# A change to a kernel

A Trainium2 kernel in raw Bass. Each change is traced through the code before it is run; then its result is given, and at the end why.

## The inputs

From the reference program:

~~~python
D_MODEL = 1024
BATCH = 1
SEQ = 256
DEPTH = 1
DEC_BATCH = 8
DEC_SEQ = 1
PAST_LEN = 256
PAGE_SIZE = 128
HEAD_DIM = 64
N_HEADS = D_MODEL // HEAD_DIM
ATTN_WIDTH = N_HEADS * HEAD_DIM
ROT_DIM = HEAD_DIM // 4
ROPE_THETA = 500000.0
MOBA_BLOCK = 256
MOBA_TOPK = 3
Q_CHUNK = 64
SSM_HEAD_DIM = 64
SSM_WIDTH = D_MODEL
SSM_HEADS = SSM_WIDTH // SSM_HEAD_DIM
SSM_GROUPS = 2
D_STATE = 128
CONV_W = 4
SSD_CHUNK = 128
CONV_DIM = SSM_WIDTH + 2 * SSM_GROUPS * D_STATE
MIX_WIDTH = ATTN_WIDTH + SSM_WIDTH
IN_COLS = 3 * ATTN_WIDTH + SSM_WIDTH + CONV_DIM + SSM_HEADS
PEER_HEADS = 8
PEER_NKEYS = 128
PEER_EXPERTS = PEER_NKEYS * PEER_NKEYS
PEER_QDIM = 256
PEER_TOPK = 16
PEER_CHUNK = 256
EPS = 1e-6
NEG_INF = -1e30
kernel_name = 'hybrid_moba_ssd_peer_step'
~~~

The reference program's inputs, by name, type and shape:

~~~text
x_prompt: float32 [1, 256, 1024]
x_sample: float32 [8, 1, 1024]
cache_k: float32 [1, 20, 128, 16, 64]
cache_v: float32 [1, 20, 128, 16, 64]
page_table: int32 [8, 2]
state_conv: float32 [1, 8, 3, 1536]
state_ssm: float32 [1, 8, 16, 64, 128]
g_mix: float32 [1, 1024]
w_in: float32 [1, 1024, 5648]
conv_w: float32 [1, 4, 1536]
conv_b: float32 [1, 1536]
dt_bias: float32 [1, 16]
a_log: float32 [1, 16]
d_skip: float32 [1, 16]
g_attn: float32 [1, 1024]
g_ssd: float32 [1, 1024]
w_out: float32 [1, 2048, 1024]
g_ffn: float32 [1, 1024]
peer_wq: float32 [1, 1024, 2048]
peer_keys: float32 [1, 8, 2, 128, 128]
peer_u: float32 [1, 16384, 1024]
peer_v: float32 [1, 16384, 1024]
g_final: float32 [1024]
~~~

## The kernel

This version passes the check below. Parts that the changes do not touch are left out, as marked.

~~~python
import math
from contextlib import ExitStack
import numpy as np
import concourse.bass as bass
from concourse import mybir
ALU = mybir.AluOpType
ACT = mybir.ActivationFunctionType
F32 = mybir.dt.float32
F32R = mybir.dt.float32r
BF16 = mybir.dt.bfloat16
U32 = mybir.dt.uint32
I32 = mybir.dt.int32
AX_X = mybir.AxisListType.X
P = 128
D = 1024
KD = D // P
TP = 256
NB = 8
NT = TP + NB
TT = TP // P
TILES = TT + 1
HD = 64
NH = 16
PAST = 256
PAGE = 128
NPG = PAST // PAGE
ROT = HD // 4
GROUPS = 2
CONV_W = 4
CONV_CH = 12
# ... lines 31 to 33 left out
PROJ = 4 * KD + CONV_CH
MIXC = 2 * KD
PH = 8
NKEY = 128
TOPK = 16
RING = 4
HS, NS = 4, 6
N_IN, N_OUT, N_Q = PROJ, KD * MIXC // KD, 2 * PH
EPS = 1e-6
SCALE = HD ** -0.5
NEG = -1e30
GRP = 4
NG = NKEY // GRP
PIECE = 4 * P
RAW = 8
# ... lines 49 to 55 stand in the diff
C_SWAP = C_LAST
C_HM = C_CM + P
C_SB = C_HM + NH
C_ALL = C_SB + NB
(P_GMIX, P_CW, P_CB, P_DSK, P_GAT, P_GSSD, P_GFFN, P_GFIN, P_DTB, P_ALOG) = np.cumsum(
    [0, KD, CONV_CH * CONV_W, CONV_CH, KD, KD, KD, KD, KD, 1]).tolist()
P_ALL = P_ALOG + 1
def constants():
# ... lines 64 to 66 left out
    half = ROT // 2
# ... lines 68 to 90 left out
def build(nc, t):
    ctx = ExitStack()
    with ctx:
        def sb(name, shape, dt=F32, where=ctx):
            return where.enter_context(nc.sbuf_tensor(name, shape, dt))
        def ps(name, where, shape=(P, 512)):
            return where.enter_context(nc.psum_tensor(name, list(shape), F32))
        stage_sems = []
        def sem(name):
            stage_sems.append(nc.alloc_semaphore(name=name))
            return stage_sems[-1]
# ... lines 102 to 108 left out
        par = sb("par", [P, P_ALL])
        ring = sb("ring", [P, RING, KD, P])
        res = sb("res", [P, KD, NT])
        rffn = sb("rffn", [P, NT])
        ig = sb("ig", [P, 3, NT])
        ident = cst[:, C_ID:C_ID + P]
        ones = cst[:, C_ONE:C_ONE + P]
# ... lines 116 to 120 left out
            def link(*ins):
                for x in ins:
                    x.then_inc(s, 1)
                n[0] += len(ins)
                eng.wait_ge(s, n[0])
# ... lines 126 to 128 left out
            def link(*ins):
                for x in ins:
                    x.then_inc(s, 1)
                n[0] += len(ins)
                eng.wait_ge(s, base + n[0])
            return link
        def opened(eng, *sems):
            for s in sems:
                eng.sem_inc(s, 1)
# ... lines 138 to 166 left out
        row = sb("row", [NH, 2, TP], where=st)
# ... lines 168 to 176 left out
        def part(flat, at, *shape):
            n = math.prod(shape)
            names = "abcde"[:len(shape)]
            flat = flat[:, at:at + n]
            if len(shape) == 1:
                return flat
            return flat.rearrange(f"p ({' '.join(names)}) -> p {' '.join(names)}", **dict(zip(names[1:], shape[1:])))
# ... lines 184 to 189 left out
        spot = 2 * GROUPS * NB * P
# ... lines 191 to 218 left out
        outs = [0]
        def store(eng, dst, src, n=1):
            outs[0] += n
            return eng.dma_start(dst, src).then_inc(out_done, 16)
# ... lines 223 to 235 left out
        rows, x_turned, bcd, x_copied, xw_ready, d_ready, eb_ready, e_ready, w_ready, hb_ready, h0_copied, h1_done, y_ready, y_done = map(
            sem, ("rows", "x_turned", "bcd", "x_copied", "xw_ready", "d_ready", "eb_ready", "e_ready", "w_ready", "hb_ready",
                  "h0_copied", "h1_done", "y_ready", "y_done"))
# ... lines 239 to 252 left out
        CT = [CONV_CH - 4 + n for n in range(4)] + list(range(KD))
        N_PAGES = 2 * NB * NPG
        with nc.Block() as block:
            @block.sync
            def _(sp):
# ... lines 258 to 272 left out
                def page(n):
# ... lines 274 to 276 left out
                    at = sp.value_load(ptab[0:1, b * NPG + g:b * NPG + g + 1], min_val=0, max_val=t["n_pool"] - 1)
# ... lines 278 to 592 left out
            def _(act):
# ... lines 594 to 603 left out
                def copy(i):
                    at = CT[i] if i < CONV_CH else (Q0, K0, V0, Z0)[(i - CONV_CH) % 4] + (i - CONV_CH) // 4
                    act.wait_ge(ring_used[i % RING], i // RING + 2)
                    nc.scalar.copy(proj[:, at, :], pj[i % 2][:, 0:NT]).then_inc(pj_copied, 1)
# ... lines 608 to 690 left out
                def sample_exps(b):
                    act.wait_ge(max6, b + 1)
                    nc.scalar.activation(p6[:, b], (swb, yb)[b % 2][0:NH, 0:PAST], ACT.Exp, bias=s6[:, 2, b:b + 1], scale=SCALE,
                                         accum_out=s6[:, 3, b:b + 1])
# ... lines 695 to 722 left out
            def _(dve):
# ... lines 724 to 729 left out
                def link(*ins):
                    for x in ins:
                        n = mark(x)
                    dve.wait_ge(own, n)
# ... lines 734 to 792 left out
                for k in range(TT):
                    last = acs[:, (k + 1) * P - 1:(k + 1) * P]
# ... lines 795 to 810 left out
                for k in range(TT):
                    at = k * GROUPS * P
# ... lines 813 to 819 left out
                def head_rows(c):
                    if c:
                        dve.wait_ge(bcd, c)
                    for j in range(2):
                        at = C_ID + 2 * c + j
                        ins = nc.vector.tensor_scalar(row[:, j], acs[:], cst[0:NH, at:at + 1], None, ALU.mult)
                    ins.then_inc(rows, 1)
                def ssd_in(c):
# ... lines 828 to 830 left out
                    for k in range(TT):
                        te = tokh[:, k, 2, 2 * c:2 * c + 2].unsqueeze(2).broadcast_to([P, 2, HD])
                        ins = nc.vector.tensor_tensor(xw[:, k].rearrange("p (j f) -> p j f", j=2),
# ... lines 834 to 836 left out
                    for j in range(2):
                        for k in range(TT):
                            ins = nc.vector.tensor_scalar(dec[:, j, k * P:(k + 1) * P], bcp[:, j * TP + k * P:j * TP + (k + 1) * P],
                                                          tokh[:, k, 0, 2 * c + j:2 * c + j + 1], 0.0, ALU.subtract, ALU.min)
                    ins.then_inc(d_ready, 1)
                def ssd_weights(c):
                    g = c * GROUPS // KD
                    for j in range(2):
# ... lines 845 to 850 left out
                        ins = nc.vector.tensor_tensor(cs[:, j], eb[:, j], proj[:, C0 + g, P:TP], ALU.mult)
                    ins.then_inc(w_ready, 1)
                def ssd_state(c):
                    dve.wait_ge(h0_copied, c + 1)
                    for j in range(2):
                        f = slice(j * HD, (j + 1) * HD)
                        ins = nc.vector.scalar_tensor_tensor(out=h1[:, c, f], in0=h0[:, f], scalar=eb[:, j, P - 1:P],
# ... lines 858 to 860 left out
                def ssd_out(c):
                    dve.wait_ge(y_ready, c + 1)
                    for j in range(2):
                        r = slice(j * HD, (j + 1) * HD)
                        ins = nc.vector.scalar_tensor_tensor(out=mix[r, c + KD, 0:TP], in0=proj[r, c + X0, 0:TP],
# ... lines 866 to 877 left out
                def rope(c, n):
                    at = (Q0, K0)[n] + c
# ... lines 880 to 882 left out
                    first = mark(nc.vector.tensor_tensor(tmp[:, 0], proj[:, at, :], rope_c, ALU.mult))
# ... lines 884 to 887 left out
                def masked(c):
                    at = []
# ... lines 890 to 1005 left out
                for d in range(KD):
                    i = N_IN + 6 + d if d < 6 else N_IN + 2 * d + 1
                    dve.wait_ge(ring_used[i % RING], i // RING + 2)
                    nc.vector.tensor_tensor(res[:, d, :], res[:, d, :], out_bank[d][:, 0:NT], ALU.add).then_inc(res_done, 1)
                dve.wait_ge(res_done, KD)
        st.close()
        recycle()
        N_U = NPIECE // 2
# ... lines 1014 to 1035 stand in the diff
                    return flat
                return flat.rearrange(f"p ({' '.join(names)}) -> p {' '.join(names)}", **dict(zip(names[1:], shape[1:])))
            xn = view(KD, NT)
# ... lines 1039 to 1049 left out
            ab = view(2, TT, PH + 1, TOPK).bitcast(U32)
            abf = view(2, TT, PH + 1, TOPK)
            rs = view(TT, PH + 1)
# ... lines 1053 to 1066 stand in the diff
                "scaled", "sq8_done", "sum8", "var8", "root8", "sumt", "srep_done", "roott"))
            (keys_in, cleared, xn_done, x_split, sm_moved, found_done, exp8, sub8, g_done, back, turned8,
# ... lines 1069 to 1082 stand in the diff
                @block.sync
                def _(sp):
                    sp.dma_start(keys, t["keys"]).then_inc(keys_in, 16)
                    with sp.Fori(base + 1, base + N_Q // RING) as i:
                        load_ring(sp, i)
                    for r in range(RAW):
                        sp.wait_ge(ring_used[r // 2], base + N_Q // RING + 1)
                        sp.dma_start(raw[:, r], t["uv"][r]).then_inc(raw_full[r], 16)
                    for b in range(2):
                        sp.wait_ge(sc_copied[b], 4 * N_Q // RING + 1)
                    for h in range(PH):
                        sp.dma_start(scs2[h * NB:(h + 1) * NB], scs[0:NB, 2 * h:2 * h + 2]).then_inc(sm_moved, 16)
                    def stream(first, end):
                        with sp.Fori(first, end) as i:
                            for r in range(RAW):
                                sp.wait_ge(lo_done, i * RAW + (r - RAW + 1))
                                sp.dma_start(raw[:, r], t["uv"][i * RAW + r]).then_inc(raw_full[r], 16)
                    stream(1, R0 // 4 - 1)
                    sp.wait_ge(g_done, 2)
# ... lines 1102 to 1119 stand in the diff
                    def square_sums():
                        pe.wait_ge(sq8_done, KD)
# ... lines 1122 to 1127 stand in the diff
                        for n in range(TT + 1):
                            of = rffn[0:1, n * P:(n + 1) * P] if n < TT else srep[0:1]
                            mm = nc.tensor.matmul(stb[0:of.shape[1], n:n + 1], of, ones[0:1, 0:1], start=True, stop=True)
                        mm.then_inc(sumt, 1)
                    for i in range(N_Q // RING):
                        for kind, s in order:
# ... lines 1134 to 1141 left out
                            else:
# ... lines 1143 to 1146 left out
                                for k in range(TILES):
                                    n = min(P, NT - k * P)
                                    mm = nc.tensor.matmul(scb[b][0:n, k * P:(k + 1) * P], qst[:, s, k * P:k * P + n],
                                                          keys[:, i * RING + s, :], start=True, stop=True)
                                mm.then_inc(sc_ready[b], 1)
                            if i == 0 and (kind, s) == ("q", 1):
# ... lines 1153 to 1160 stand in the diff
                            r = 2 * j + a
                            pe.wait_ge(hi_done, turn * RAW + (r + 1))
                            for n, (m, x) in enumerate(((0, 0), (0, 1), (1, 0))):
                                if m == 1:
                                    pe.wait_ge(lo_done, turn * RAW + (r + 1))
# ... lines 1166 to 1169 left out
                            mm.then_inc(used, 1)
                    def route(m):
                        if m >= 2:
                            pe.wait_ge(g_kept, m - 1)
                        pe.wait_ge(g_b, m + 1)
                        for j in range(TG):
# ... lines 1176 to 1196 stand in the diff
                        for j in range(4):
                            up(i, j)
                    pe.wait_ge(found_done, 4)
                    pe.wait_ge(g_done, 2)
                    pe.wait_ge(back, 16 * PH)
                    for n in range(3):
                        if n == 2:
                            pe.wait_ge(ig_done, 1)
# ... lines 1205 to 1208 left out
                                            ).then_inc(turned8, 1)
                    for s in range(LATE):
                        up((R0 + s) // 4, (R0 + s) % 4)
# ... lines 1212 to 1225 stand in the diff
                    def high(piece):
                        r = piece % RAW
                        act.wait_ge(raw_full[r], 16 * (piece // RAW) + 16)
                        if piece >= HL:
                            act.wait_ge(used, piece - HL + 1)
                        nc.scalar.copy(hl[:, r % HL, 0], raw[:, r]).then_inc(hi_done, 1)
                    for k in range(KD):
                        nc.scalar.activation(sq8[:, k], res[:, k], ACT.Square).then_inc(sq8_done, 1)
                    for i in range(N_Q // RING):
                        for kind, s in order:
                            b = s % 2
                            if kind == "q":
                                act.wait_ge(ring_used[s], i + (base + 2))
                                act.wait_ge(sc_ready[b], i * 2 + 1)
                                nc.scalar.copy(qst[:, s], qb[s][:, 0:NT]).then_inc(q_copied[s], 1)
# ... lines 1241 to 1246 stand in the diff
                                    nc.scalar.copy(rtok[0:PH * NB, TT:TT + 1], stb[0:PH * NB, TT:TT + 1]).then_inc(roott, 1)
                            else:
                                act.wait_ge(sc_ready[b], i * 2 + (s // 2 + 2))
                                nc.scalar.copy(scp[:, i * RING + s].rearrange("p t n -> p (t n)"), scb[b][:, 0:TP]
                                               ).then_inc(sc_copied[b], 1)
                                nc.scalar.copy(scs[0:NB, i * RING + s, :], scb[b][0:NB, TP:TP + P]).then_inc(sc_copied[b], 1)
# ... lines 1253 to 1255 left out
                    nc.scalar.copy(akey, iota).then_inc(key_laid, 1)
                    def gelu(row):
                        act.wait_ge(used, 2 * row + 2)
                        src, cut = ub[row % 2], TG * min(max(row - R0, 0), NTG)
                        if row == R0:
# ... lines 1261 to 1268 stand in the diff
                    def keep(m):
                        act.wait_ge(g_out, m + 1)
                        nc.scalar.copy(acts[:, R0 + m + 1:NKEY, m * TG:(m + 1) * TG].rearrange("p c t -> p t c"),
                                       rb[m % 2][:].rearrange("p (t c) -> p t c", t=TG)[:, :, R0 + m + 1:NKEY]).then_inc(g_kept, 1)
# ... lines 1273 to 1281 left out
                    def weighted_high(g, n):
                        if g == 0:
                            act.wait_ge(used, N_U)
                            act.wait_ge(g_out, NTG)
                            act.wait_ge(row_done, LATE - 1)
                        else:
                            act.wait_ge(used, g * RAW + (N_U - RAW))
                        nc.scalar.copy(split[:, g % 2, 2 * n], acts[:, g * GRP + n, :]).then_inc(wg_hi, 1)
                    for n in range(GRP):
                        weighted_high(0, n)
                    for g in range(NG):
                        for n in range(RAW):
                            piece = N_U + HL + g * RAW + n
                            if piece < NPIECE:
# ... lines 1296 to 1307 stand in the diff
                        nc.vector.tensor_scalar(xn[:, k], res[:, k], par[:, P_GFFN + k:P_GFFN + k + 1], None, ALU.mult
                                                ).then_inc(scaled, 1)
                    nc.vector.memset(siu[:, :, :, PH], 0).then_inc(cleared, 1)
# ... lines 1311 to 1313 left out
                    for n in range(BR):
                        w = BW // BR
                        nc.vector.tensor_scalar(bkey[:, n, 0:w], iota[:, 0:w], float(n * w), None, ALU.add).then_inc(cleared, 1)
                    dve.wait_ge(cleared, 4 + BR)
                    nc.vector.tensor_copy(tick[:, 1:2], tick[:, 0:1]).then_inc(x_split, 1)
# ... lines 1319 to 1321 left out
                    nc.vector.reciprocal(rffn[:], rffn[:]).then_inc(var8, 1)
                    def split_x():
                        dve.wait_ge(root8, 1)
                        nc.vector.tensor_copy(srep[0:1].rearrange("p (h b) -> p h b", h=PH), rffn[0:1, TP:NT].unsqueeze(1).broadcast_to([1, PH, NB])
                                              ).then_inc(srep_done, 1)
# ... lines 1327 to 1335 stand in the diff
                        link(*[nc.vector.max_index(idx[:, 0:8], val[:, 0:8], src) for src, spare, val, idx in lanes])
                        link(*[nc.vector.match_replace(spare, val[:, 0:8], src, -3e38) for src, spare, val, idx in lanes])
                        link(*[nc.vector.max(val[:, 8:16], spare) for src, spare, val, idx in lanes])
# ... lines 1339 to 1380 left out
                    nc.vector.reciprocal(rs, rs).then_inc(g_done, 1)
# ... lines 1382 to 1384 left out
                    for n in range(3):
                        dve.wait_ge(turned8, n + 1)
# ... lines 1387 to 1392 stand in the diff
                        ts = slice(m * TG, (m + 1) * TG)
                        nc.vector.tensor_tensor(av[:, m % 2], akey.unsqueeze(1).broadcast_to([P, TG, P]),
                                                ig[:, 1, ts].unsqueeze(2).broadcast_to([P, TG, P]), ALU.is_equal)
                        for j in range(TG):
                            at = m * TG + j
                            hot = nc.vector.tensor_scalar(bv[:, m % 2, j], bkey[:, :, 0:BW // BR], ig[:, 0, at:at + 1],
                                                          ig[:, 2, at:at + 1], ALU.is_equal, ALU.mult)
                        hot.then_inc(g_b, 1)
                    def weigh(m):
                        dve.wait_ge(g_mm, m + 1)
                        dve.wait_ge(gelu_done, R0 + m + 1)
# ... lines 1404 to 1406 left out
                    def finish(row):
                        cut = TG * min(row - R0, NTG)
                        dve.wait_ge(gelu_done, row + 1)
                        dve.wait_ge(g_kept, min(row - R0, NTG))
                        nc.vector.tensor_tensor(acts[:, row, 0:cut], acts[:, row, 0:cut], gtmp[:, row % 2, 0:cut],
                                                ALU.mult).then_inc(row_done, 1)
# ... lines 1413 to 1421 left out
                    def parts(g, p):
                        for s in range(GRP):
# ... lines 1424 to 1453 stand in the diff
    x = {k: np.asarray(v) for k, v in inputs.items()}
    n_pool = x["cache_k"].shape[1]
    col = lambda a: np.ascontiguousarray(a.reshape(-1, P).T)
# ... lines 1457 to 1465 left out
    par = np.zeros((P, P_ALL), np.float32)
    for at, v in ((P_GMIX, col(x["g_mix"][0])), (P_CB, col(x["conv_b"][0])), (P_DSK, col(np.repeat(x["d_skip"][0], HD))),
                  (P_GAT, col(x["g_attn"][0])), (P_GSSD, col(x["g_ssd"][0])), (P_GFFN, col(x["g_ffn"][0])),
                  (P_GFIN, col(x["g_final"])),
                  (P_CW, x["conv_w"][0].T.reshape(CONV_CH, P, CONV_W).transpose(1, 0, 2).reshape(P, -1))):
        par[:, at:at + v.shape[1]] = v
    par[0:NH, P_DTB], par[0:NH, P_ALOG] = x["dt_bias"][0], x["a_log"][0]
    ins = {
# ... lines 1474 to 1477 left out
        "keys": x["peer_keys"][0].reshape(2 * PH, NKEY, P).transpose(2, 0, 1),
        "state_conv": x["state_conv"][0].reshape(NB, CONV_W - 1, CONV_CH, P).transpose(3, 2, 0, 1),
        "state_ssm": x["state_ssm"][0].reshape(NB, KD, P, P).transpose(2, 1, 0, 3),
# ... lines 1481 to 1491 stand in the diff
    arrays = {}
    for name, a in ins.items():
        a = np.ascontiguousarray(a)
        arrays[f"in_{name}"] = a
# ... lines 1496 to 1504 stand in the diff
    conv_p = np.asarray(r["out_conv_p"]).transpose(2, 1, 0).reshape(1, 1, CONV_W - 1, -1)
    conv_s = np.asarray(r["out_conv_s"]).transpose(2, 3, 1, 0).reshape(1, NB, CONV_W - 1, -1)
# ... lines 1507 to 1511 left out
~~~

## The check

Each version is built for the chip and then run in the instruction-level simulator with its race detector on. The run must end, and the outputs must be finite and agree with the reference within bounds. A version can fail by a data race, a semaphore race, a deadlock, NaN or inf, wrong values, a read of memory that it has not written, or a refusal by the build. The simulator fills memory that was never written with NaN and refuses most reads of bytes that still belong to an earlier tile.

## Change 1, to the kernel above

~~~diff
--- before.py
+++ after.py
@@ -49,7 +49,11 @@
 HL = 4
 NPIECE = 2 * NKEY * D // PIECE
 TG = 4
-NTG = NT // TG
+NTG = TP // TG
+GS = 12
+GD = 16
+GX = 28
+LO_V = (3, 7)
 R0 = 60
 BR, BW = 5, 130
 C_ID, C_ONE, C_IOTA, C_LAST, C_ROPC, C_ROPS, C_AM, C_CM = np.cumsum([0, P, P, P, P, NT, NT, 3 * P]).tolist()
@@ -1014,22 +1018,32 @@
         MT = TT * P
         LATE = NKEY - R0
         with ExitStack() as s8:
-            split = sb("split", [P, 2, KD, NT], F32R, where=s8)
-            acts = sb("acts", [P, NKEY, NT], where=s8)
+            split = sb("split", [P, 2, KD, TP], F32R, where=s8)
+            acts = sb("acts", [P, NKEY, TP], where=s8)
             hl = sb("hl", [P, HL, 2, PIECE], F32R, where=s8)
             av = sb("av", [P, 2, TG, P], where=s8)
             bv = sb("bv", [P, 2, TG, BW], where=s8)
             bkey = sb("bkey", [P, BR, BW // BR + 2], where=s8)
-            gtmp = sb("gtmp", [P, 2, NT], where=s8)
+            gtmp = sb("gtmp", [P, 2, TP], where=s8)
             warm = sb("warm", [P, 1], where=s8)
-            sq10, y10 = acts[:, 0:KD], acts[:, KD:2 * KD]
+            xst = sb("xst", [NB, D], where=s8)
+            eidx = sb("eidx", [P, NB], I32, where=s8)
+            hdot = sb("hdot", [P, 2, NB], where=s8)
+            wz = sb("wz", [P, NB, NB], where=s8)
+            ss = sb("ss", [P, TILES, 2], where=s8)
+            rs10 = sb("rs10", [P, TILES], where=s8)
+            head = acts[:].rearrange("p r n -> p (r n)")
+            rows8 = part(head, 0, NB, D)
+            xb, prod = part(head, NB * D, 2, D), part(head, (NB + 2) * D, D)
+            gfin, y10 = part(head, (NB + 3) * D, D), part(head, (NB + 4) * D, TILES, D)
+            sqd = part(head, (NB + 4 + TILES) * D, D)
             tail = acts[:, R0:NKEY].rearrange("p r n -> p (r n)")
             spot = [0]
             def view(*shape):
                 n = math.prod(shape)
                 at = spot[0]
                 spot[0] += n
-                assert spot[0] <= LATE * NT
+                assert spot[0] <= LATE * TP
                 names = "abcde"[:len(shape)]
                 flat = tail[:, at:at + n]
                 if len(shape) == 1:
@@ -1053,14 +1067,14 @@
             tick = view(2)
             rtok = view(TT + 1)
             srep = view(PH * NB)
-            sq8, xs = acts[:, 0:KD], acts[:, KD:2 * KD]
+            sq8, xs = part(head, 0, KD, NT), part(head, KD * NT, KD, NT)
             found = view(3, TT, PH + 1, TOPK)
             fsm = keys[0:NB, 0:3].rearrange("p n (h k) -> p n h k", h=PH)
             raw = ring[:].rearrange("p (a s) k n -> p (a s k n)", a=1).rearrange("p (r n) -> p r n", r=RAW)
             bank = [ps(f"bank{i}", s8) for i in range(8)]
             qb, scb, tb = bank[4:8], bank[2:4], bank[4:6]
             s8b, stb = bank[0], bank[1]
-            ub, rb, vb = bank[0:2], bank[2:4], bank[4:8]
+            ub, rb, acc, smp = bank[0:2], bank[2:4], bank[4:8], bank[0:2]
             akey = bank[7][:, 0:P]
             sib = [part(bank[6], 0, 2, PH + 1, TOPK), part(bank[7], P, 2, PH + 1, TOPK)]
             scaled, sq8_done, sum8, var8, root8, sumt, srep_done, roott = map(sem, (
@@ -1069,14 +1083,19 @@
              ig_done, key_laid) = map(sem, (
                  "keys_in", "cleared", "xn_done", "x_split", "sm_moved", "found_done", "exp8", "sub8",
                  "g_done", "back", "turned8", "ig_done", "key_laid"))
-            squared10, sum10, var10, root10, y_done = map(sem, ("squared10", "sum10", "var10", "root10", "y10_done"))
+            (xst_ready, xst_done, eidx_done, dot_done, gelu_s, wz_zero, wz_done, smp_done, gfin_in, acc_done, sq10, var10, root10,
+             y_done, lo_dve, x_kept) = map(sem, (
+                 "xst_ready", "xst_done", "eidx_done", "dot_done", "gelu_s", "wz_zero", "wz_done", "smp_done",
+                 "gfin_in", "acc_done", "sq10", "var10", "root10", "y10_done", "lo_dve", "x_kept"))
             q_copied = [sem(f"q_copied{i}") for i in range(RING)]
             sc_ready = [sem(f"sc_ready{i}") for i in range(2)]
             sc_copied = [sem(f"sc_copied{i}") for i in range(2)]
             raw_full = [sem(f"raw_full{i}") for i in range(RAW)]
-            (hi_done, lo_done, used, gelu_done, g_b, g_mm, g_out, g_kept, row_done, wg_hi, wg_done, acc_done) = map(sem, (
-                "hi_done", "lo_done", "piece_used", "gelu_done", "g_b", "g_mm", "g_out", "g_kept", "row_done", "wg_hi", "wg_done",
-                "acc_done"))
+            (hi_done, lo_done, used, gelu_done, g_b, g_mm, g_out, g_kept, row_done, wg_hi, wg_done) = map(sem, (
+                "hi_done", "lo_done", "piece_used", "gelu_done", "g_b", "g_mm", "g_out", "g_kept", "row_done", "wg_hi", "wg_done"))
+            rows_in = [sem(f"rows_in{b}") for b in range(NB)]
+            x_in8 = [sem(f"x_in8{b}") for b in range(2)]
+            LO_P = [r for r in range(RAW) if r not in LO_V]
             base = (N_IN + N_OUT) // RING
             order = [("q", 0), ("q", 1), ("s", 0), ("q", 2), ("s", 1), ("q", 3), ("s", 2), ("s", 3)]
             with nc.Block() as block:
@@ -1102,18 +1121,74 @@
                     sp.wait_ge(found_done, 4)
                     for h in range(PH):
                         sp.dma_start(fsm[:, :, h], found[h * NB:(h + 1) * NB, :, 0, PH]).then_inc(back, 16)
-                    stream(R0 // 4 - 1, NPIECE // RAW)
-                    for n in range(4):
-                        sp.wait_ge(y_done, 2 * n + 2)
-                        store(sp, t["y_out"][:, 2 * n:2 * n + 2], y10[:, 2 * n:2 * n + 2])
+                    stream(R0 // 4 - 1, N_U // RAW)
+                    def v_piece(g, r):
+                        return t["v_rows"][bass.ds(g * GRP + r // 2, 1)].rearrange("a p n -> p (a n)")[:, r % 2 * (D // 2):(r % 2 + 1) * (D // 2)]
+                    for r in range(RAW):
+                        sp.wait_ge(lo_done, N_U - RAW + r + 1)
+                        sp.dma_start(raw[:, r], v_piece(0, r)).then_inc(raw_full[r], 16)
+                    def v_stream(first, end):
+                        with sp.Fori(first, end) as i:
+                            for r in range(RAW):
+                                if r in LO_V:
+                                    sp.wait_ge(lo_dve, i * len(LO_V) + (LO_V.index(r) + 1 - len(LO_V)))
+                                else:
+                                    sp.wait_ge(lo_done, i * len(LO_P) + (N_U + LO_P.index(r) + 1 - len(LO_P)))
+                                sp.dma_start(raw[:, r], v_piece(i, r)).then_inc(raw_full[r], 16)
+                    sp.wait_ge(xst_done, 2)
+                    sp.dma_start(t["x_rows"], xst[:]).then_inc(x_kept, 16)
+                    v_stream(1, GS + 2)
+                    sp.wait_ge(x_kept, 16)
+                    for b in range(NB):
+                        if b == 0:
+                            sp.wait_ge(wg_done, GRP * GS)
+                            sp.wait_ge(wg_hi, GRP * GS)
+                            sp.dma_start(gfin, t["g_fin"]).then_inc(gfin_in, 16)
+                        if b >= 2:
+                            sp.wait_ge(dot_done, b - 1)
+                        sp.dma_start(xb[:, b % 2], t["x_rows"][b:b + 1].broadcast_to([P, D])).then_inc(x_in8[b % 2], 16)
+                        if b == 1:
+                            v_stream(GS + 2, GD + 2)
+                        if b >= 2:
+                            v_stream(GD + b, GD + b + 1)
+                    v_stream(GD + NB, NG)
+                    for n in range(2 * TT + 2):
+                        k, half = (TT, n) if n < 2 else ((n - 2) // 2, n % 2)
+                        rows = NB if k == TT else P
+                        sp.wait_ge(y_done, n + 1)
+                        store(sp, t["y_out"][k * P:k * P + rows, half * (D // 2):(half + 1) * (D // 2)],
+                              y10[0:rows, k, half * (D // 2):(half + 1) * (D // 2)])
                     sp.wait_ge(out_done, 16 * outs[0])
                 @block.gpsimd
                 def _(pool):
-                    with pool.Fori(0, NPIECE // RAW) as i:
+                    def low(piece, r):
+                        pool.wait_ge(hi_done, piece + 1)
+                        nc.gpsimd.tensor_tensor(hl[:, r % HL, 1], raw[:, r], hl[:, r % HL, 0].bitcast(F32),
+                                                ALU.subtract).then_inc(lo_done, 1)
+                    def v_lows(first, end):
+                        with pool.Fori(first, end) as i:
+                            for r in LO_P:
+                                low(i * RAW + (N_U + r), r)
+                    with pool.Fori(0, N_U // RAW) as i:
                         for r in range(RAW):
-                            pool.wait_ge(hi_done, i * RAW + (r + 1))
-                            nc.gpsimd.tensor_tensor(hl[:, r % HL, 1], raw[:, r], hl[:, r % HL, 0].bitcast(F32),
-                                                    ALU.subtract).then_inc(lo_done, 1)
+                            low(i * RAW + r, r)
+                    v_lows(0, GS)
+                    pool.wait_ge(wg_done, GRP * GS)
+                    pool.wait_ge(wg_hi, GRP * GS)
+                    pool.wait_ge(eidx_done, 1)
+                    for b in range(NB):
+                        nc.gpsimd.indirect_dma_start(rows8[:, b], None, t["u_rows"], bass.IndirectOffsetOnAxis(ap=eidx[:, b:b + 1], axis=0)
+                                                     ).then_inc(rows_in[b], 16)
+                        if b % 4 == 3:
+                            v_lows(GS + b // 4, GS + b // 4 + 1)
+                    v_lows(GS + 2, GD + NB)
+                    for b in range(NB):
+                        pool.wait_ge(dot_done, b + 1)
+                        nc.gpsimd.indirect_dma_start(rows8[:, b], None, t["v_flat"], bass.IndirectOffsetOnAxis(ap=eidx[:, b:b + 1], axis=0)
+                                                     ).then_inc(rows_in[b], 16)
+                        if b % 4 == 3:
+                            v_lows(GD + NB + b // 4, GD + NB + b // 4 + 1)
+                    v_lows(GD + NB + 2, NG)
                 @block.tensor
                 def _(pe):
                     opened(pe, *sc_ready)
@@ -1122,6 +1197,12 @@
                         for k in range(KD):
                             mm = nc.tensor.matmul(s8b[:, 0:NT], ones, sq8[:, k], start=(k == 0), stop=(k == KD - 1))
                         mm.then_inc(sum8, 1)
+                    def turn_samples():
+                        pe.wait_ge(xn_done, 1)
+                        pe.wait_ge(roott, 2)
+                        for k in range(KD):
+                            nc.tensor.transpose(smp[k // 4][0:NB, k % 4 * P:(k % 4 + 1) * P], xs[:, k, TP:NT], ident
+                                                ).then_inc(xst_ready, 1)
                     def scales_by_token():
                         pe.wait_ge(root8, 1)
                         pe.wait_ge(srep_done, 1)
@@ -1153,8 +1234,10 @@
                                 square_sums()
                             if i == 2 and (kind, s) == ("q", 1):
                                 scales_by_token()
+                            if i == 3 and (kind, s) == ("q", 1):
+                                turn_samples()
                     def up(turn, j, wait=True):
-                        out = ub[j % 2][:, 0:NT]
+                        out = ub[j % 2][:, 0:TP]
                         if wait:
                             pe.wait_ge(gelu_done, turn * 4 + (j - 1))
                         for a in range(2):
@@ -1176,21 +1259,44 @@
                             mm = nc.tensor.matmul(rb[m % 2][:, j * P:(j + 1) * P], av[:, m % 2, j], bv[:, m % 2, j, 0:P],
                                                   start=True, stop=True)
                         mm.then_inc(g_mm, 1)
-                    def down(g, p):
-                        pe.wait_ge(wg_done, g * GRP + GRP)
-                        for d in range(KD):
-                            pe.wait_ge(acc_done, g * KD + (d - 3 + 4))
-                            pe.wait_ge(hi_done, g * RAW + (d + 1 + N_U))
-                            out = vb[d % 4][:, 0:NT]
-                            for n, (m, x) in enumerate(((0, 0), (0, 1), (1, 0))):
-                                if m == 1:
-                                    pe.wait_ge(lo_done, g * RAW + (d + 1 + N_U))
-                                for s in range(GRP):
-                                    mm = nc.tensor.matmul(out, hl[:, d % HL, m, s * P:(s + 1) * P], split[:, p, 2 * s + x],
-                                                          start=(s == 0 and n == 0), stop=(s == GRP - 1 and n == 2))
-                            mm.then_inc(used, 1)
+                    def down(g, p, last=False):
+                        for s in range(GRP):
+                            pe.wait_ge(wg_done, g * GRP + (s + 1))
+                            for half in range(2):
+                                r = 2 * s + half
+                                end = last and s == GRP - 1
+                                pe.wait_ge(hi_done, g * RAW + (N_U + r + 1))
+                                for a, m in ((0, 0), (1, 0), (0, 1)):
+                                    if m == 1:
+                                        if r in LO_V:
+                                            pe.wait_ge(lo_dve, g * len(LO_V) + (LO_V.index(r) + 1))
+                                        else:
+                                            pe.wait_ge(lo_done, g * len(LO_P) + (N_U + LO_P.index(r) + 1))
+                                    for k in range(TT):
+                                        mm = nc.tensor.matmul(acc[2 * k + half][:], split[:, p, 2 * s + a, k * P:(k + 1) * P],
+                                                              hl[:, r % HL, m], start=False, stop=(end and m == 1))
+                                        if end and m == 1:
+                                            mm.then_inc(acc_done, 1)
+                                if end:
+                                    continue
+                                mm.then_inc(used, 1)
+                    def residual(out, rows, at):
+                        for k in range(KD):
+                            nc.tensor.matmul(out[k // 4][0:rows, k % 4 * P:(k % 4 + 1) * P], res[:, k, at:at + rows], ident,
+                                             start=(k % 4 == 0), stop=False)
+                    def samples():
+                        pe.wait_ge(gelu_done, NKEY)
+                        residual(smp, NB, TP)
+                        pe.wait_ge(wz_done, 1)
+                        for b in range(NB):
+                            pe.wait_ge(rows_in[b], 32)
+                            for half in range(2):
+                                mm = nc.tensor.matmul(smp[half][0:NB], wz[:, b], rows8[:, b, half * (D // 2):(half + 1) * (D // 2)],
+                                                      start=False, stop=(b == NB - 1))
+                        mm.then_inc(smp_done, 1)
                     pe.wait_ge(x_split, 3)
                     pe.wait_ge(roott, 2)
+                    pe.wait_ge(xst_done, 2)
                     for j in range(4):
                         up(0, j, wait=j > 1)
                     with pe.Fori(1, R0 // 4) as i:
@@ -1212,14 +1318,15 @@
                         if s < NTG:
                             route(s)
                     pe.wait_ge(row_done, LATE - 1)
-                    opened(pe, *[acc_done] * 4)
-                    with pe.Fori(0, NG // 2) as i:
+                    pe.wait_ge(ig_done, 3)
+                    for k in range(TT):
+                        residual(acc[2 * k:2 * k + 2], P, k * P)
+                    with pe.Fori(0, GX // 2) as i:
                         for p in range(2):
                             down(i * 2 + p, p)
-                    for k in range(KD):
-                        pe.wait_ge(squared10, k + 1)
-                        mm = nc.tensor.matmul(rb[0][:, 0:NT], ones, sq10[:, k], start=(k == 0), stop=(k == KD - 1))
-                    mm.then_inc(sum10, 1)
+                    samples()
+                    for g in range(GX, NG):
+                        down(g, g % 2, g == NG - 1)
                 @block.scalar
                 def _(act):
                     opened(act, *q_copied, *sc_copied)
@@ -1241,6 +1348,10 @@
                                 if i == 0 and s == 2:
                                     act.wait_ge(var8, 1)
                                     nc.scalar.activation(rffn[:], rffn[:], ACT.Sqrt).then_inc(root8, 1)
+                                if i == N_Q // RING - 1 and s == 2:
+                                    for half in range(2):
+                                        act.wait_ge(xst_ready, 4 * half + 4)
+                                        nc.scalar.copy(xst[:, half * (D // 2):(half + 1) * (D // 2)], smp[half][0:NB]).then_inc(xst_done, 1)
                                 if i == 2 and s == 2:
                                     act.wait_ge(sumt, 1)
                                     nc.scalar.copy(rtok[:, 0:TT], stb[:, 0:TT]).then_inc(roott, 1)
@@ -1261,8 +1372,8 @@
                             act.wait_ge(ig_done, 3)
                         if row > R0 + 2:
                             act.wait_ge(row_done, row - R0 - 2)
-                        if cut < NT:
-                            ins = nc.scalar.activation(acts[:, row, cut:NT], src[:, cut:NT], ACT.Gelu)
+                        if cut < TP:
+                            ins = nc.scalar.activation(acts[:, row, cut:TP], src[:, cut:TP], ACT.Gelu)
                         if cut:
                             ins = nc.scalar.activation(gtmp[:, row % 2, 0:cut], src[:, 0:cut], ACT.Gelu)
                         ins.then_inc(gelu_done, 1)
@@ -1296,12 +1407,25 @@
                                 high(piece)
                             if n < GRP and g < NG - 1:
                                 weighted_high(g + 1, n)
+                        if g == GD + NB:
+                            act.wait_ge(dot_done, NB)
+                            nc.scalar.activation(hdot[:, 1], hdot[:, 0], ACT.Gelu).then_inc(gelu_s, 1)
                     nc.scalar.activation(warm[:], ones[:, 0:1], ACT.Sqrt)
-                    for d in range(KD):
-                        act.wait_ge(acc_done, (NG - 1) * KD + 4 + d + 1)
-                        nc.scalar.activation(sq10[:, d], res[:, d], ACT.Square).then_inc(squared10, 1)
+                    act.wait_ge(smp_done, 1)
+                    for half in range(2):
+                        nc.scalar.activation(sqd[0:NB, half * (D // 2):(half + 1) * (D // 2)], smp[half][0:NB], ACT.Square,
+                                             accum_out=ss[0:NB, TT, half:half + 1]).then_inc(sq10, 1)
                     act.wait_ge(var10, 1)
-                    nc.scalar.activation(gtmp[:, 0], gtmp[:, 1], ACT.Sqrt).then_inc(root10, 1)
+                    nc.scalar.activation(rs10[0:NB, TT:TT + 1], rs10[0:NB, TT:TT + 1], ACT.Sqrt).then_inc(root10, 1)
+                    act.wait_ge(sq10, 2)
+                    for n, (k, half) in enumerate(((0, 0), (1, 0), (0, 1), (1, 1))):
+                        act.wait_ge(acc_done, n + 1)
+                        nc.scalar.activation(prod[:, 0:D // 2], acc[2 * k + half][:], ACT.Square, accum_out=ss[:, k, half:half + 1]
+                                             ).then_inc(sq10, 1)
+                        act.wait_ge(sq10, n + 3)
+                        if half:
+                            act.wait_ge(var10, k + 2)
+                            nc.scalar.activation(rs10[:, k:k + 1], rs10[:, k:k + 1], ACT.Sqrt).then_inc(root10, 1)
                 @block.vector
                 def _(dve):
                     for k in range(KD):
@@ -1327,9 +1451,9 @@
                         dve.wait_ge(scaled, KD)
                         nc.vector.tensor_tensor(xs, xn, rffn[:].unsqueeze(1).broadcast_to([P, KD, NT]), ALU.mult).then_inc(xn_done, 1)
                         dve.wait_ge(xn_done, 1)
-                        nc.vector.tensor_copy(split[:, 0], xs).then_inc(x_split, 1)
+                        nc.vector.tensor_copy(split[:, 0], xs[:, :, 0:TP]).then_inc(x_split, 1)
                         dve.wait_ge(x_split, 2)
-                        nc.vector.tensor_tensor(split[:, 1], xs, split[:, 0].bitcast(F32), ALU.subtract).then_inc(x_split, 1)
+                        nc.vector.tensor_tensor(split[:, 1], xs[:, :, 0:TP], split[:, 0].bitcast(F32), ALU.subtract).then_inc(x_split, 1)
                     split_x()
                     def top16(lanes):
                         link(*[nc.vector.max(val[:, 0:8], src) for src, spare, val, idx in lanes])
@@ -1387,6 +1511,9 @@
                         nc.vector.tensor_copy(ig[:, n], tb[n % 2][:, 0:NT]).then_inc(ig_done, 1)
                     dve.wait_ge(ig_done, 3)
                     dve.wait_ge(key_laid, 1)
+                    nc.vector.scalar_tensor_tensor(out=eidx[:], in0=ig[:, 0, TP:NT], scalar=float(P), in1=ig[:, 1, TP:NT],
+                                                   op0=ALU.mult, op1=ALU.add).then_inc(eidx_done, 1)
+                    nc.vector.memset(wz[:], 0.0).then_inc(wz_zero, 1)
                     def one_hots(m):
                         if m >= 2:
                             dve.wait_ge(g_mm, m - 1)
@@ -1424,30 +1551,54 @@
                             dve.wait_ge(wg_hi, g * GRP + (s + 1))
                             nc.vector.tensor_tensor(split[:, p, 2 * s + 1], acts[:, g * GRP + s, :], split[:, p, 2 * s].bitcast(F32),
                                                     ALU.subtract).then_inc(wg_done, 1)
-                    def add(g, ds):
-                        for d in ds:
-                            dve.wait_ge(used, g * RAW + (d + 1 + N_U))
-                            nc.vector.tensor_tensor(res[:, d], res[:, d], vb[d % 4][:, 0:NT], ALU.add).then_inc(acc_done, 1)
+                    def low(g, n):
+                        r = LO_V[n]
+                        dve.wait_ge(hi_done, g * RAW + (N_U + r + 1))
+                        nc.vector.tensor_tensor(hl[:, r % HL, 1], raw[:, r], hl[:, r % HL, 0].bitcast(F32), ALU.subtract).then_inc(lo_dve, 1)
+                    def dot(b):
+                        dve.wait_ge(rows_in[b], 16)
+                        dve.wait_ge(x_in8[b % 2], 16 * (b // 2) + 16)
+                        link(nc.vector.tensor_tensor(prod, rows8[:, b], xb[:, b % 2], ALU.mult))
+                        nc.vector.tensor_reduce(hdot[:, 0, b:b + 1], prod, AX_X, ALU.add).then_inc(dot_done, 1)
+                        dve.wait_ge(dot_done, b + 1)
                     dve.wait_ge(row_done, LATE - 1)
                     dve.wait_ge(g_out, NTG)
                     parts(0, 0)
-                    with dve.Fori(0, NG // 2 - 1) as i:
+                    with dve.Fori(0, GD // 2) as i:
                         for p in range(2):
-                            add(i * 2 + p, range(2))
+                            low(i * 2 + p, 0)
                             parts(i * 2 + (p + 1), 1 - p)
-                            add(i * 2 + p, range(2, 8))
-                    add(NG - 2, range(2))
-                    parts(NG - 1, 1)
-                    add(NG - 2, range(2, 8))
-                    add(NG - 1, range(8))
-                    dve.wait_ge(sum10, 1)
-                    link(nc.vector.tensor_scalar(gtmp[:, 1], rb[0][:, 0:NT], 1.0 / D, EPS, ALU.mult, ALU.add))
-                    nc.vector.reciprocal(gtmp[:, 1], gtmp[:, 1]).then_inc(var10, 1)
-                    dve.wait_ge(root10, 1)
-                    dve.wait_ge(acc_done, NG * KD + 4)
-                    for k in range(KD):
-                        nc.vector.scalar_tensor_tensor(out=y10[:, k], in0=res[:, k], scalar=par[:, P_GFIN + k:P_GFIN + k + 1],
-                                                       in1=gtmp[:, 0], op0=ALU.mult, op1=ALU.mult).then_inc(y_done, 1)
+                            low(i * 2 + p, 1)
+                    for g in range(GD, NG):
+                        low(g, 0)
+                        if g < NG - 1:
+                            parts(g + 1, 1 - g % 2)
+                        if GD <= g < GD + NB:
+                            dot(g - GD)
+                        low(g, 1)
+                        if g == GD + NB + 1:
+                            dve.wait_ge(gelu_s, 1)
+                            dve.wait_ge(wz_zero, 1)
+                            nc.vector.tensor_tensor(wz[:].rearrange("p a b -> p (a b)")[:, ::NB + 1], hdot[:, 1], ig[:, 2, TP:NT], ALU.mult
+                                                    ).then_inc(wz_done, 1)
+                    def norm(k, rows, n):
+                        dve.wait_ge(sq10, n)
+                        link(nc.vector.tensor_tensor(rs10[0:rows, k:k + 1], ss[0:rows, k, 0:1], ss[0:rows, k, 1:2], ALU.add))
+                        link(nc.vector.tensor_scalar(rs10[0:rows, k:k + 1], rs10[0:rows, k:k + 1], 1.0 / D, EPS, ALU.mult, ALU.add))
+                        nc.vector.reciprocal(rs10[0:rows, k:k + 1], rs10[0:rows, k:k + 1]).then_inc(var10, 1)
+                    def scale(k, rows, n, out):
+                        dve.wait_ge(root10, n)
+                        for half in range(2):
+                            at = slice(half * (D // 2), (half + 1) * (D // 2))
+                            nc.vector.scalar_tensor_tensor(out=y10[0:rows, k, at], in0=out[half][0:rows], scalar=rs10[0:rows, k:k + 1],
+                                                           in1=gfin[0:rows, at], op0=ALU.mult, op1=ALU.mult).then_inc(y_done, 1)
+                    dve.wait_ge(gfin_in, 16)
+                    norm(TT, NB, 2)
+                    scale(TT, NB, 1, smp)
+                    norm(0, P, 5)
+                    scale(0, P, 2, acc[0:2])
+                    norm(1, P, 6)
+                    scale(1, P, 3, acc[2:4])
 def kernel(**inputs):
     import concourse.bacc as _bacc
     from concourse.bass_utils import run_bass_kernel_spmd as _run
@@ -1481,11 +1632,12 @@
         "page_table": x["page_table"].astype(np.int32).reshape(1, -1),
         "cache_k": x["cache_k"][0].reshape(n_pool, PAGE, KD, P).transpose(0, 3, 2, 1).reshape(n_pool, P, D),
         "cache_v": x["cache_v"][0].reshape(n_pool, PAGE, D),
-        "uv": np.concatenate([
-            x["peer_u"][0].reshape(NKEY, P, 2, KD // 2, P).transpose(0, 2, 4, 3, 1).reshape(-1, P, PIECE),
-            x["peer_v"][0].reshape(NG, GRP, P, KD, P).transpose(0, 3, 2, 1, 4).reshape(-1, P, PIECE)]),
+        "uv": x["peer_u"][0].reshape(NKEY, P, 2, KD // 2, P).transpose(0, 2, 4, 3, 1).reshape(-1, P, PIECE),
+        "u_rows": x["peer_u"][0].reshape(NKEY * P, D),
+        "v_rows": x["peer_v"][0].reshape(NKEY, P, D),
+        "g_fin": np.broadcast_to(x["g_final"], (P, D)),
     }
-    outs = {"y_out": (P, KD, NT), "k_out": (P, KD, NT), "v_out": (P, KD, NT), "conv_p": (P, CONV_CH, CONV_W - 1),
+    outs = {"y_out": (NT, D), "k_out": (P, KD, NT), "v_out": (P, KD, NT), "conv_p": (P, CONV_CH, CONV_W - 1),
             "conv_s": (P, CONV_CH, NB, CONV_W - 1), "ssm_p": (P, KD, P), "ssm_s": (P, KD, NB, P)}
     nc = _bacc.Bacc("TRN2", target_bir_lowering=False, num_devices=1)
     t = {"n_pool": n_pool}
@@ -1496,9 +1648,12 @@
         t[name] = nc.dram_tensor(f"in_{name}", a.shape, mybir.dt.from_np(a.dtype), kind="ExternalInput").ap()
     for name, shape in outs.items():
         t[name] = nc.dram_tensor(f"out_{name}", shape, F32, kind="ExternalOutput").ap()
+    t["x_rows"] = nc.dram_tensor("x_rows", (NB, D), F32, kind="Internal").ap()
+    t["v_flat"] = t["v_rows"].rearrange("c p n -> (c p) n")
     build(nc, t)
     r = _run(nc, [arrays], core_ids=[0]).results[0]
-    tok = {n: np.asarray(r[f"out_{n}"]).transpose(2, 1, 0).reshape(NT, D) for n in ("y_out", "k_out", "v_out")}
+    tok = {n: np.asarray(r[f"out_{n}"]).transpose(2, 1, 0).reshape(NT, D) for n in ("k_out", "v_out")}
+    tok["y_out"] = np.asarray(r["out_y_out"])
     heads = lambda a: (a[:TP].reshape(1, 1, TP, NH, HD), a[TP:].reshape(1, NB, 1, NH, HD))
     k_p, k_s = heads(tok["k_out"])
     v_p, v_s = heads(tok["v_out"])
~~~

### Trace

1. Hunks in order.
 - NTG becomes 64; GS, GD, GX and LO_V are added.
 - `split`, `acts` and `gtmp` shrink to TP. `xst`, `eidx`, `hdot`, `wz`, `ss`, `rs10` are new, and so are the `head` overlays.
 - Banks 4..7 become `acc`; banks 0..1 are also `smp`. About 20 more semaphores.
 - SP: V pieces from `v_rows`, an `x_rows` round trip, `xb`, `gfin`, six stores.
 - Pool: six lows per V group, two gathers per sample. DVE takes r = 3 and 7, the dots and the norm.
 - PE: sample transposes, `down` with tokens on partitions, `residual`, `samples`.
 - ACT: `xst` copies, sample gelu, squares. Host: new arrays and output layout.

2. Space. Saved: `acts` 128·8·4 = 4096, `split` 512, `gtmp` 64, together 4672 B. Added: 4096 + 32 + 64 + 256 + 24 + 12 = 4484 B. The net is a decrease. The assertion limit of `view` falls from 17952 to 17408 words, while several views are left out, so that total cannot be formed and carries no finding.

3. Overlays of `head`. `rows8` covers words 0..8191 (rows 0..31), `xb` rows 32..39, `prod` 40..43, `gfin` 44..47, `y10` 48..59, `sqd` 60..63. Are rows 0..47 still read when the DMAs write? SP and Pool both wait `wg_done` and `wg_hi` at 48, which is all of groups 0..11. `prod` is written by DVE after its own `wg_hi` waits. `y10` and `sqd` come after the later groups were consumed. Closed. The early `xs` ends at word 4224. PE waits `xst_done` 2 before its first `up`, so gelu rows cannot overwrite it before the transposes read it.

4. Banks 0 and 1 in `turn_samples`. `s8b` and `stb` lived there. `roott` ≥ 2 follows ACT's last `stb` copy, and `xn_done` follows the DVE work on the scale. ACT reads bank 0 after four transposes, while PE writes bank 1. PE's next use of them is behind `xst_done`. No conflict.

5. Banks 4..7. `residual` writes bank 7, where `akey` lay. The last `one_hots` reader is group 63, and `route(63)` waits `g_b` 64. The `tb` readers are closed by `ig_done` 3. In each bank `start=(k % 4 == 0)` clears the bits once, and the other three column blocks then find clear bits and overwrite. The Trainium skill's PSUM page gives exactly this idiom for disjoint columns. All later matmuls have start False and add, so the residual seed goes through PE and is not lost.

6. Expert index. `route` puts ig[1] on the partition and ig[0] on the row, so expert = 128·ig0 + ig1, which is what `eidx` computes; the values are exact in fp32. `u_rows` and `v_flat` have that row order. The transposed `xs` has column k·128+p, the natural D order. `[:, ::9]` of 64 elements takes 0, 9, ..., 63: eight, the diagonal, so `wz[:, b]` touches only output row b.

7. V piece counts. LO_P = [0,1,2,4,5,6]. Group 0, r=0: PE waits `lo_done` 257; r=4 waits 260. Group 31, r=6: 31·6+256+6 = 448, the final Pool count. For r=3, `lo_dve` runs 1, 3, ..., 63; for r=7, 2, 4, ..., 64. SP reloading group 1: r=0 waits 257, r=3 waits `lo_dve` 1, r=7 waits 2. Correct. Does DVE's first write of slot 3 collide with Pool's last U write there? `high` waits `used` at piece-3, which follows PE's read of that write, and DVE waits `hi_done`. Closed.

8. `split` reuse. For g'=1 ACT waits `used` 256; for g'=17, 384, meaning groups through 15 are consumed. `parts` waits `wg_hi`, hence the same order. PE's finer wait `g*GRP + (s + 1)` covers both hi and lo of s.

9. Possible cycle among SP, Pool and DVE. SP loads to group 13, then x 0 and x 1, then 14..17. At b=2 it waits for dot 0, made in DVE's group 16, whose loads exist. It then loads group 18. At b=7 it waits `dot_done` 6 (group 21) and loads group 23. `dot(b)` in group 16+b needs x b, issued before group 16+b's load. Pool's first gathers follow group 11's lows; its second ones follow group 23's lows. Gather 7 waits dot 7 in DVE group 23, needing no Pool low of group 25. ACT waits dot 8 at the end of its group 24, after `weighted_high(24)`; DVE needs `gelu_s` only in group 25. `low(25, 1)` needs ACT's group 25, after the gelu. PE asks `wz_done` only after group 27. There is no cycle.

10. DVE order within a group: `low(g, 0)` needs piece r=3, converted in ACT's previous group. Then `parts` needs `weighted_high(g+1, 3)`, after `high` of r=7, which needs r=3 used; its low is already issued. `low(g, 1)` follows. Progress holds.

11. Gathers and semaphores. Each `rows_in[b]` has its second increment only after `dot_done` b+1, so the wait at 16 cannot be met by mixed DMAs. `x_in8` is likewise separated by `dot_done`. The x DMA reads DRAM behind `x_kept` 16, as the skill's DMA page requires for a dependent DMA. `prod` is reused only after the wait on `dot_done`.

12. Ending. `acc_done` comes in order (k,half) = (0,0),(1,0),(0,1),(1,1), the order ACT uses. `sq10`: samples give 2, then 3..6. `norm(0)` waits 5, when ACT has finished banks 4 and 5; DVE then reads those while ACT squares bank 7. `norm(1)` waits 6. `var10` and `root10` alternate 1, 2, 3 without a cycle. Stores take `y_done` 1..6 as TT, 0, 1. `y_out` rows 256..263 are the samples, matching the host. One PSUM input per DVE operation, and no Pool operand in PSUM.

13. Samples at the end: `smp` waits `gelu_done` 128, so ACT has left banks 0 and 1. `rows_in[b]` ≥ 32 covers the v row. The last-group pieces omit `used`, and no remaining `high` or `weighted_high` asks for them.

14. Forecast. No fault was found. The riskiest new access is the reuse of `acts` rows 0..47 by DMA, closed by the pair of waits at `GRP * GS`. What remains is the unseen view total and builder acceptance of the new access patterns. A pass is expected.

Verdict before the run: it passes the check (chance of passing: 80 in 100).

### Result

The version passed the check. It also gave the right result on a Trainium2 chip.

## Why change 1 passed

A near version failed with a semaphore race:

~~~text
SemaphoreRace: DVE (I-11793) waits for semaphore $133 u_in >= 16, which can be met by Pool (I-4259) (incremented it to 16) and also by Pool (I-4299) (incremented it to 128): on hardware the wait may pass after either.
~~~

From that version to this one (the hunks that bear on the fault; one other is left out):

~~~diff
--- before.py
+++ after.py
@@ -1094,4 +1094,6 @@
             (hi_done, lo_done, used, gelu_done, g_b, g_mm, g_out, g_kept, row_done, wg_hi, wg_done) = map(sem, (
                 "hi_done", "lo_done", "piece_used", "gelu_done", "g_b", "g_mm", "g_out", "g_kept", "row_done", "wg_hi", "wg_done"))
+            rows_in = [sem(f"rows_in{b}") for b in range(NB)]
+            x_in8 = [sem(f"x_in8{b}") for b in range(2)]
             LO_P = [r for r in range(RAW) if r not in LO_V]
             base = (N_IN + N_OUT) // RING
@@ -1145,5 +1147,5 @@
                         if b >= 2:
                             sp.wait_ge(dot_done, b - 1)
-                        sp.dma_start(xb[:, b % 2], t["x_rows"][b:b + 1].broadcast_to([P, D])).then_inc(x_in8, 16)
+                        sp.dma_start(xb[:, b % 2], t["x_rows"][b:b + 1].broadcast_to([P, D])).then_inc(x_in8[b % 2], 16)
                         if b == 1:
                             v_stream(GS + 2, GD + 2)
@@ -1177,5 +1179,5 @@
                     for b in range(NB):
                         nc.gpsimd.indirect_dma_start(rows8[:, b], None, t["u_rows"], bass.IndirectOffsetOnAxis(ap=eidx[:, b:b + 1], axis=0)
-                                                     ).then_inc(u_in, 16)
+                                                     ).then_inc(rows_in[b], 16)
                         if b % 4 == 3:
                             v_lows(GS + b // 4, GS + b // 4 + 1)
@@ -1184,5 +1186,5 @@
                         pool.wait_ge(dot_done, b + 1)
                         nc.gpsimd.indirect_dma_start(rows8[:, b], None, t["v_flat"], bass.IndirectOffsetOnAxis(ap=eidx[:, b:b + 1], axis=0)
-                                                     ).then_inc(v_in, 16)
+                                                     ).then_inc(rows_in[b], 16)
                         if b % 4 == 3:
                             v_lows(GD + NB + b // 4, GD + NB + b // 4 + 1)
@@ -1288,5 +1290,5 @@
                         pe.wait_ge(wz_done, 1)
                         for b in range(NB):
-                            pe.wait_ge(v_in, 16 * (b + 1))
+                            pe.wait_ge(rows_in[b], 32)
                             for half in range(2):
                                 mm = nc.tensor.matmul(smp[half][0:NB], wz[:, b], rows8[:, b, half * (D // 2):(half + 1) * (D // 2)],
@@ -1555,6 +1557,6 @@
                         nc.vector.tensor_tensor(hl[:, r % HL, 1], raw[:, r], hl[:, r % HL, 0].bitcast(F32), ALU.subtract).then_inc(lo_dve, 1)
                     def dot(b):
-                        dve.wait_ge(u_in, 16 * (b + 1))
-                        dve.wait_ge(x_in8, 16 * (b + 1))
+                        dve.wait_ge(rows_in[b], 16)
+                        dve.wait_ge(x_in8[b % 2], 16 * (b // 2) + 16)
                         link(nc.vector.tensor_tensor(prod, rows8[:, b], xb[:, b % 2], ALU.mult))
                         nc.vector.tensor_reduce(hdot[:, 0, b:b + 1], prod, AX_X, ALU.add).then_inc(dot_done, 1)
~~~

The place most open to failure is the gathers. Pool issues `rows8[:, b]` transfers without waiting for one another's completion: four, then one group of lows, then four more. A semaphore common to all eight could reach 16 from mixed parts of several gathers. The skill's DMA page states the rule: two DMAs in flight on one semaphore can satisfy a wait before the earlier one has landed, so each in-flight slot needs its own.

The near version shows it. All eight gathers incremented `u_in` (8 × 16 = 128), and the message says that DVE's wait for 16 can be met by the Pool instruction that made it 16 or by the one that made it 128. `x_in8` and `v_in` were shared in the same way; the message does not name them, so a race there is likely, not shown.

Here `rows_in[b]` counts one buffer. Its second increment is issued only after `pool.wait_ge(dot_done, b + 1)`, and `dot(b)` has by then passed `dve.wait_ge(rows_in[b], 16)`. PE's wait for 32 therefore means both gathers. `x_in8[b % 2]` is refilled only behind `sp.wait_ge(dot_done, b - 1)`, after the dot that consumed the same half.

The trace in hindsight. Step 11 decided it: it saw that the second increment of `rows_in[b]` follows `dot_done`, and that `x_in8` is separated likewise. One sentence of step 13 is false: not all last-group pieces omit `used`. Only the two of `s == GRP - 1` (r = 6 and 7) skip it through `continue`; r = 0 to 5 still increment it, and `high` of the last group's r = 4 to 7 waits for the counts of r = 0 to 3. The conclusion holds for the two pieces that do omit it. The recounted values hold: 4672 B saved against 4484 B added, final `lo_done` 448 and `lo_dve` 64, and rows 0 to 47 freed at 48. Step 14 left open the `view` total, which rests on left-out lines, and the builder's acceptance of the new patterns; the pass settles both. Steps 9 and 10 also lean on left-out lines of ACT's loop and of its first V pieces, and the pass found no deadlock there. Step 11 gave the DMA rule only for the DRAM read, not for the shared count that the near version got wrong.

To carry over. When a change adds several DMAs that are in flight together, check that each buffer that is waited for by itself has its own semaphore, and that a second DMA on it is issued only after the consumer has passed the wait for the first, or after a wait for the first DMA's full count.
